# A change to a kernel

A Trainium2 kernel in raw Bass. Each change is traced through the code before it is run; then its result is given, and at the end why.

## The inputs

From the reference program:

~~~python
D_MODEL = 2048
BATCH = 1
SEQ = 512
DEPTH = 1
NSA_HEADS = 16
NSA_GROUPS = 4
NSA_HPG = NSA_HEADS // NSA_GROUPS
NSA_DIM = 64
NSA_WIDTH = NSA_HEADS * NSA_DIM
KV_WIDTH = NSA_GROUPS * NSA_DIM
N_KV_STREAMS = 6
CMP_BLOCK = 32
CMP_STRIDE = 16
CMP_HIDDEN = 256
SEL_BLOCK = 64
SEL_TOPK = 16
WINDOW = 512
QUERY_BLOCK = 128
SGU_GROUPS = 8
SGU_GROUP_DIM = 128
SGU_WIDTH = SGU_GROUPS * SGU_GROUP_DIM
SGU_CHUNK = 128
N_BRANCHES = 2
MEM_TOKENS = 256
MEM_HEADS = 4
MEM_DIM = 128
MEM_WIDTH = MEM_HEADS * MEM_DIM
FFN_HIDDEN = (8 * D_MODEL + 3 * 256 - 1) // (3 * 256) * 256
NORM_EPS = 1e-6
MASK_VALUE = -1e30
FORCED_SCORE = 1e6
IN_SPLITS = (NSA_WIDTH, N_KV_STREAMS * KV_WIDTH, NSA_HEADS * 3, SGU_WIDTH, SGU_WIDTH, N_BRANCHES * D_MODEL)
IN_WIDTH = sum(IN_SPLITS)
kernel_name = "hybrid_nsa_sgu_gated_block"
~~~

## The kernel

This version passes the check below. Parts that the changes do not touch are left out, as marked.

~~~python
import concourse.bass as bass
from concourse import mybir
from contextlib import ExitStack
F32 = mybir.dt.float32
F32R = mybir.dt.float32r
BF16 = mybir.dt.bfloat16
ACT = mybir.ActivationFunctionType
ALU = mybir.AluOpType
AX = mybir.AxisListType
P = 128
T = 512
TC = T // P
D = 2048
DK = D // P
MEM = 256
MC = MEM // P
HEADS, GROUPS, HD = 16, 4, 64
# ... lines 18 to 23 left out
FF = (8 * D + 3 * 256 - 1) // (3 * 256) * 256
FK = FF // P
PLAIN = 3
PAIRS = FK - PLAIN
HK, HT = DK // 2, T // 2
# ... lines 29 to 34 left out
KIB = 1024
# ... lines 36 to 53 left out
        self.first = prev is None
# ... lines 55 to 62 left out
    def at(self, p):
        return p // 2, p % 2
# ... lines 65 to 69 left out
NCP = 32
CMP, SEL, WIN = range(3)
# ... lines 72 to 109 left out
    at, left, spent = [], list(range(tiles)), 0
# ... lines 111 to 138 left out
def natural(p):
    return p % 2 == 1 or p == PAIRS - 1
def build(nc, x, mem, norm_mix_g, w_in, cmp_pe_k, cmp_k_w1, cmp_k_b1, cmp_k_w2, cmp_pe_v, cmp_v_w1,
# ... lines 142 to 146 left out
    with ExitStack() as ctx:
        def sem(name):
            return ctx.enter_context(nc.semaphore(name))
        base = (nc.sbuf_base + 63) // 64 * 64
        A = base + 32 * KIB
        B = A + 64 * KIB
        B2 = B + 32 * KIB
        C = B + 64 * KIB
        K = C + 40 * KIB
        def at(name, shape, dt, offset):
            return nc.alloc_sbuf_tensor_at(name, shape, dt, offset=offset)
# ... lines 158 to 192 left out
        oa_hi = at("oa_hi", [P, 8, T], F32R, B2)
        oa_lo = at("oa_lo", [P, 8, T], F32R, B2 + 16 * KIB)
# ... lines 195 to 206 left out
        pb = at("pb", [P, 2, T], F32, C + 12 * KIB)
        gate_in = at("gate_in", [P, 2, 2, T], F32, C + 16 * KIB)
        merged = at("merged", [P, 2, T], F32, C + 24 * KIB)
# ... lines 210 to 217 stand in the diff
        mv_rows = at("mv_rows", [P, MC, 512], F32, A + 20 * KIB)
        mq_t = at("mq_t", [P, MH, T], F32, A + 24 * KIB)
        m_prob = at("m_prob", [P, 3, MEM], F32, A + 32 * KIB)
# ... lines 221 to 226 left out
        ff = at("ff", [P, T], F32, C + 4 * KIB)
        raw_f = [at("raw_f0", [P, 2, 2, HK * P], F32, A), at("raw_f1", [P, 2, 2, HK * P], F32, base)]
        wf_hi = [at(f"wf_hi{i}", [P, HK, P], F32R, o) for i, o in enumerate((base + 16 * KIB, A + 16 * KIB, base + 20 * KIB))]
# ... lines 230 to 243 stand in the diff
        h_lo = at("h_lo", [P, 4, HT], F32R, C + 4 * KIB)
        h_sum = spare_lo[:, 0:4, HT:T]
        hs_lo, hs_hi = tok_lo[:, 0:4, HT:T], tok_lo[:, 4:8, HT:T]
        tail = (nc.sbuf_usable_end - 3 * KIB) // 64 * 64
        h_hi = at("h_hi", [P, 3, HT], F32R, tail)
        acc = at("acc", [P, TC, D], F32, B2)
# ... lines 250 to 256 left out
        h_first = [tok_hi[:, 0:8].rearrange("p (a b) t -> p a b t", b=4)[:, :, 2:4, 0:HT]] + \
                  [tok_lo[:, 4 * i:4 * i + 4, 0:HT].rearrange("p (m w) t -> p m w t", w=2) for i in range(2)] + \
                  [at(f"h_first{j}", [P, 2, 2, HT], F32R, A + (4 * j - 12) * KIB)[:] for j in range(3, 7)]
        h_full = [at(f"h_full{j}", [P, 4, 2, HT], F32R, o) for j, o in enumerate(
# ... lines 261 to 283 left out
        ffn_rms_bc = const("ffn_rms_bc", [P, T])
# ... lines 285 to 298 left out
        bank = [banks[:, b] for b in range(8)]
# ... lines 300 to 422 left out
        t_summed = sem("t_summed")
        t_hi_done = sem("t_hi_done")
        t_lo_done = sem("t_lo_done")
        f_landed = [sem("f_landed0"), sem("f_landed1")]
        sums_done = sem("sums_done")
        f_hi = sem("f_hi")
        f_lo = sem("f_lo")
        f_unit = sem("f_unit")
        p_kept = sem("p_kept")
        joined = sem("joined")
        z_silu = sem("z_silu")
        z_done = sem("z_done")
        blocks_kept, sums_kept = sem("blocks_kept"), sem("sums_kept")
        plain_back = sem("plain_back")
        h_landed = [sem(f"h_landed{i}") for i in range(4)]
        s1_copied = sem("s1_copied")
        s1_added = sem("s1_added")
# ... lines 440 to 444 left out
        block = ctx.enter_context(nc.Block())
        def wait(eng, s, value):
            if not isinstance(value, int) or value > 0:
                eng.wait_ge(s, value)
# ... lines 449 to 468 left out
            return (PH["mk"] if p < 4 else PH["mv"],) + PH["mk"].at(p % 4)
        UNITS = 7 * PAIRS
# ... lines 471 to 480 stand in the diff
        REST_AT = {7: 0, 8: 1, 9: 2, 10: 3}
        F0_ITEMS = 8 * PLAIN
        GRAN0 = [UNITS + sum(7 * OUT_H[c] // 2 for c, _ in OUT_RUNS[:cb]) for cb in range(len(OUT_RUNS) + 1)]
        GRANULES = [(cb, j, q) for cb, (c, _) in enumerate(OUT_RUNS) for j in range(7) for q in range(OUT_H[c] // 2)]
        def halves_of(cb):
            return OUT_H[OUT_RUNS[cb][0]] // 2
        def granule(cb, j, q=0):
            return GRAN0[cb] + j * halves_of(cb) + q
        def unit_end(cb, j):
            return granule(cb, j) + halves_of(cb)
# ... lines 491 to 506 stand in the diff
        W_LANDED = {}
        count = [*PH["end"].landed0, landed_pair(PAIRS - 1), landed_pair(PAIRS - 2)]
        for k, (cb, what) in enumerate(W_ORDER):
            before = count[k % 4]
            count[k % 4] += 16 * loads(cb)
            W_LANDED[cb, what] = k % 4, before, count[k % 4]
        def w_raw(cb, what):
            if cb == 0:
                return wo_first[what]
            return wo_raw[(4 * (cb - 1) + what) % 6][:, 0:2 * halves_of(cb)]
        def w_sum(tile, cb):
            return tile[:, 4 - 2 * halves_of(cb):4]
        W_FREE = {G0: 4, G1: 5, U0: 4, U1: 6}
# ... lines 520 to 546 left out
        fi_v = w_ffn_in[0].rearrange("(k p) n -> p k n", p=P)
# ... lines 548 to 551 left out
        def _(sp):
# ... lines 553 to 622 left out
            def blocks_out(n):
                sp.wait_ge(t_hi_done, HK + 2 * n + 1)
                sp.dma_start(h_dram[4:7, :, n, 0].rearrange("j p t -> p j t"), h_hi[:].bitcast(F32)).then_inc(blocks_kept, 16)
                sp.wait_ge(t_lo_done, HK + 2 * n + 1)
                sp.dma_start(h_dram[4:7, :, n, 1].rearrange("j p t -> p j t"), h_lo[:, 1:4].bitcast(F32)).then_inc(blocks_kept, 16)
            def sums_out(n):
                sp.wait_ge(t_hi_done, HK + 2 * n + 2)
                sp.dma_start(h_dram[0:4, :, n, 0].rearrange("j p t -> p j t"), hs_hi.bitcast(F32)).then_inc(sums_kept, 16)
                sp.wait_ge(t_lo_done, HK + 2 * n + 2)
                sp.dma_start(h_dram[0:4, :, n, 1].rearrange("j p t -> p j t"), hs_lo.bitcast(F32)).then_inc(sums_kept, 16)
            for p in range(PAIRS):
                if p == 1:
                    sp.wait_ge(split_done, PH["f0"].end())
                if p >= 2:
                    sp.wait_ge(f_lo, 7 * (p - 1))
# ... lines 638 to 643 stand in the diff
                    sums_out((p - 4) // 2)
            def weights_in(cb, what):
                c, b = OUT_RUNS[cb]
                f = 2 * OF * b + OF * W_COL[what]
                k, before, _ = W_LANDED[cb, what]
                if cb > 0:
                    q = 4 * (cb - 1) + what
                    if q >= 6:
                        old, kind = divmod(q - 6, 4)
                        sp.wait_ge(f_lo, unit_end(old + 1, W_FREE[kind]))
                    wait(sp, w_landed[k], before)
                for k0, k1, m in weight_rows(c):
                    n = hidden_tile(m, W_HALF[what])
                    sp.dma_start(w_raw(cb, what)[:, k0:k1], fo_v[:, n:n + 2 * (k1 - k0) - 1:2, f:f + OF]).then_inc(w_landed[k], 16)
            def s1_in(cb):
                c, b = OUT_RUNS[cb]
                f = 2 * OF * b + OF
                if cb > 0:
                    sp.wait_ge(f_lo, unit_end(cb - 1, 1))
                    sp.wait_ge(sums_done, w_sum_at(cb - 1, 2, halves_of(cb - 1) - 1))
                for k0, k1, m in weight_rows(c):
                    n = hidden_tile(m, 0)
                    sp.dma_start(w_sum(wo_s1, cb)[:, k0:k1], fo_v[:, n:n + 2 * (k1 - k0) - 1:2, f:f + OF]).then_inc(s1_copied, 16)
            def blocks_in(c, j):
                if c > 1 or c == 1 and j < 4:
                    sp.wait_ge(f_unit, unit_end(2 * c - 1, FREE_FIRST[j] if c == 1 else j))
                wait(sp, h_landed[j % 4], H_BEFORE[c, j])
                m0, dst = OUT_M0[c], h_full[j][:] if c else h_first[j]
                if (c, j) == (0, 0):
                    for m in range(OUT_H[0]):
                        sp.dma_start(dst[:, m].bitcast(F32), h_dram[BLOCK_OF[j], :, m]).then_inc(h_landed[0], 16)
                    return
                sp.dma_start(dst.bitcast(F32), h_dram[BLOCK_OF[j], :, m0:m0 + OUT_H[c]]).then_inc(h_landed[j % 4], 16)
            def plain_in(n, tile, swapped):
                for half in range(2):
                    at = 2 * (1 - swapped) + (1 - half if swapped else half)
                    sp.dma_start(h_rows[:, at], ff_dram[tile * P:(tile + 1) * P, half * HT:(half + 1) * HT]).then_inc(plain_back, 16)
            sp.wait_ge(f_lo, 7 * (PAIRS - 1))
            weights_in(0, G0)
            weights_in(0, U0)
            weights_in(0, U1)
            weights_in(0, G1)
            sp.wait_ge(f_unit, 7 * (PAIRS - 1) + 1)
            for j in range(3):
                blocks_in(0, j)
# ... lines 689 to 701 stand in the diff
            for cb, (c, b) in enumerate(OUT_RUNS):
                def next_blocks(j):
                    if b == 1 and c + 1 < len(OUT_H) and (c > 0 or j < 4):
                        blocks_in(c + 1, j)
                if cb == 1:
                    sp.wait_ge(blocks_kept, 32 * (PAIRS // 2))
                    plain_in(0, PLAIN - 1, True)
                if cb == 3:
                    blocks_out(PAIRS // 2)
# ... lines 711 to 714 left out
                if cb == 5:
                    blocks_out(PAIRS // 2 + 1)
                    sums_out(PAIRS // 2 + 1)
                if cb == 6:
                    sp.wait_ge(blocks_kept, 32 * (FK // 2))
                    sp.wait_ge(sums_kept, 32 * (FK // 2))
# ... lines 721 to 750 left out
        def _(pe):
# ... lines 752 to 763 left out
            def group(ph, i, u, hi, lo, n=T, m=P, extra=None, ready=None, low=None, free=None):
# ... lines 765 to 769 left out
                dst = bank[b][0:m, 0:n]
# ... lines 771 to 820 left out
            def first(i):
# ... lines 822 to 942 left out
            def token_rows(n):
                i, u = ph.at(n)
                b, k0 = divmod(n, 4)
                for q in range(4):
                    k = 4 * k0 + q
                    pe.wait_ge(split_done, ph.quarter(i, u) + q + 1)
                    for c in range(TC):
                        dst, rows = bank[4 * b + c][:], slice(c * P, (c + 1) * P)
# ... lines 951 to 976 left out
            def sgu_u(i):
                for u in range(2):
                    first = isinstance(i, int) and u == 0
# ... lines 980 to 986 left out
            def ab(i):
                for u in range(2):
                    for a, (h, l) in enumerate(((oa_hi, oa_lo), (ob_hi, ob_lo))):
                        wait(pe, banks_read, ph.group(i, u) + a - 1)
                        dst = bank[(ph.group0 + a) % 2][:]
# ... lines 992 to 1039 left out
            for step in range(M_STEPS):
# ... lines 1041 to 1059 left out
                first = qi == 0
# ... lines 1061 to 1086 left out
            for n in range(2 * PLAIN):
                i, u = ph.at(n)
                dst = bank[(ph.group0 + n) % 2][:]
                pe.wait_ge(banks_read, ph.group0 + n - 1)
                for q in range(4):
                    if n == 0:
                        pe.wait_ge(xg_lo, DK + 4 * q + 4)
                    quarter(ph, i, u, q, dst, *tok, q == 0, q == 3, 4 * q)
                    if n == 0 and q == 2:
                        pe.wait_ge(summed, 2 * DK)
                        for c in range(TC):
# ... lines 1098 to 1136 stand in the diff
                pe.wait_ge(*read_at(cb - 1, 5))
                wait(pe, rest_added, 2 * k + th)
                for t in range(2):
# ... lines 1140 to 1142 left out
            for g, (cb, j, q) in enumerate(GRANULES, UNITS):
                c, b = OUT_RUNS[cb]
                pe.wait_ge(f_lo, g + 1)
# ... lines 1146 to 1148 left out
                    pe.wait_ge(*(read_at(cb, 1) if j == 3 else read_at(cb - 1, 5 if j == 5 else 3)))
                if q == 0 and j in (2, 4, 6):
                    pe.wait_ge(*read_at(cb, j - 2))
# ... lines 1152 to 1158 stand in the diff
                    pe.wait_ge(rest_added, 2 * REST_AT[cb] + 2)
                h = (h_full if c else h_first)[j]
                for k in range(2):
                    for t in range(2):
                        dst = bank[bank_of(cb, j) + t]
                        hi, lo = (h[:, 2 * q + k, w, t * P:(t + 1) * P] for w in range(2))
                        last = k == 1 and q == halves_of(cb) - 1
                        pe.matmul(dst, hi, wo_hi[g % 3][:, k], start=STARTS[j] and q == 0 and k == 0, stop=False, skip_group_check=True)
                        pe.matmul(dst, lo, wo_hi[g % 3][:, k], start=False, stop=False, skip_group_check=True)
                        mm = pe.matmul(dst, hi, wo_lo[g % 3][:, k], start=False, stop=last, skip_group_check=True)
                mm.then_inc(f_unit, 1)
        @block.vector
        def _(dve):
            def split(ph, i, u, width=P, quarters=None):
                s = ph.slot(u)
                for q in quarters or range(ph.nq):
# ... lines 1175 to 1178 left out
                    src = raw[:, s, 4 * q:4 * q + 4, 0:width]
                    dve.tensor_copy(w_hi[:, q, :, 0:width], src).then_inc(hi_done, 1)
                    dve.wait_ge(hi_done, n + 1)
                    dve.tensor_tensor(w_lo[:, q, :, 0:width], src, w_hi[:, q, :, 0:width].bitcast(F32), ALU.subtract).then_inc(split_done, 1)
# ... lines 1183 to 1193 left out
            def low(ph, i, u, q):
# ... lines 1195 to 1197 left out
                dve.tensor_tensor(w_lo[:, q], raw[:, s, 4 * q:4 * q + 4], w_hi[:, q].bitcast(F32), ALU.subtract).then_inc(split_done, 1)
            dve.wait_ge(mem_landed[0], 16)
            dve.tensor_tensor_reduce(out=junk[:, 1], in0=mem_rows[:, 0], in1=mem_rows[:, 0], scale=1.0, scalar=0.0,
                                     op0=ALU.mult, op1=ALU.add, accum_out=ss[:, 0:1]).then_inc(mem_sq, 1)
# ... lines 1202 to 1244 left out
            def key_low(n):
                i, u = divmod(n, 2)
                src = bank[(PH["k"].group0 + n) % 2]
# ... lines 1248 to 1281 left out
            def query_low(hu):
                j, pr, qi = HALVES[hu]
                for e in range(2):
                    rows = slice(e * HD, (e + 1) * HD)
# ... lines 1286 to 1434 left out
            def square_sum(n):
                dve.wait_ge(squared, DK + n + 1)
                dve.wait_ge(summed, DK + n)
                dve.tensor_tensor(sumsq[:], sumsq[:], mo_sq[:, n % 2], ALU.add).then_inc(summed, 1)
            ph = PH["mo"]
            dve.wait_ge(sumsq_zero, 2)
            for n in range(DK):
                dve.wait_ge(quarters_done, ph.quarter0 + n + 1)
                dve.tensor_tensor(xt[:, n], xt[:, n], bank[MO_BANKS[n] if n < 4 else (ph.group0 + n) % 2][:], ALU.add).then_inc(banks_read, 1)
# ... lines 1444 to 1455 left out
            def token_sums(k):
# ... lines 1457 to 1465 left out
                dve.tensor_scalar(t[:, 2], a[:, HT:T], gk, None, ALU.mult).then_inc(t_summed, 1)
                dve.wait_ge(t_summed, 5 * k + 1)
                dve.scalar_tensor_tensor(out=t[:, 0], in0=a[:, 0:HT], scalar=gk, in1=t[:, 2], op0=ALU.mult, op1=ALU.subtract).then_inc(t_summed, 1)
                dve.wait_ge(t_summed, 5 * k + 2)
                dve.scalar_tensor_tensor(out=t[:, 1], in0=b[:, HT:T], scalar=gh, in1=t[:, 0], op0=ALU.mult, op1=ALU.add).then_inc(t_summed, 1)
                dve.scalar_tensor_tensor(out=t[:, 2], in0=b[:, HT:T], scalar=gh, in1=t[:, 2], op0=ALU.mult, op1=ALU.subtract).then_inc(t_summed, 1)
                dve.wait_ge(t_summed, 5 * k + 4)
                dve.scalar_tensor_tensor(out=t[:, 3], in0=b[:, 0:HT], scalar=gh, in1=t[:, 1], op0=ALU.mult, op1=ALU.subtract).then_inc(t_summed, 1)
            def token_low(k):
                dve.wait_ge(t_hi_done, k + 1)
# ... lines 1476 to 1499 stand in the diff
                n, q = divmod(item, 4)
                low(PH["f0"], *PH["f0"].at(n), q)
                if item == 8:
                    inverse(1, ffn_rms_bc)
                    dve.wait_ge(norm_root, 3)
                    dve.reciprocal(rstd[:], ss[:]).then_inc(norm_inv, 1)
                if item % 8 == 0 or item == F0_ITEMS - 1:
# ... lines 1507 to 1509 left out
                    dve.tensor_tensor(gated[:], ffn_rms_bc[:], bank[PH["f0"].group(i, 0) % 2][:], ALU.mult).then_inc(banks_read, 1)
                if item - 1 in T_AT:
                    token_low(T_AT[item - 1])
# ... lines 1513 to 1522 stand in the diff
            def out_source(cb, j, q):
                if j == 1:
# ... lines 1525 to 1527 left out
                return w_raw(cb, {0: G0, 4: U0, 5: G1, 6: U1}[j])[:, 2 * q:2 * q + 2]
            def out_low(g):
                dve.wait_ge(f_hi, g + 1)
                dve.tensor_tensor(wo_lo[g % 3][:], out_source(*GRANULES[g - UNITS]), wo_hi[g % 3][:].bitcast(F32), ALU.subtract).then_inc(f_lo, 1)
            def landed(cb, what):
                k, _, value = W_LANDED[cb, what]
                dve.wait_ge(w_landed[k], value)
# ... lines 1535 to 1541 stand in the diff
                    dve.wait_ge(sums_done, w_sum_at(cb, 1, 0))
                else:
                    dve.wait_ge(s1_added, s1_at(cb))
                landed(cb, G0)
                dve.wait_ge(f_lo, unit_end(cb - 1, 3) if cb else UNITS)
                dve.tensor_tensor(out_source(cb, 2, q), out_source(cb, 1, q), out_source(cb, 0, q), ALU.subtract).then_inc(sums_done, 1)
            def out_sum4(cb, q):
                landed(cb, G1)
                dve.wait_ge(f_lo, granule(cb, 2, q) + 1)
                dve.tensor_tensor(out_source(cb, 3, q), out_source(cb, 2, q), out_source(cb, 5, q), ALU.subtract).then_inc(sums_done, 1)
            def out_sum3(cb, q):
                landed(cb, U0)
                dve.tensor_tensor(out_source(cb, 4, q), out_source(cb, 0, q), out_source(cb, 4, q), ALU.subtract).then_inc(sums_done, 1)
            def blocks_low(n):
                dve.wait_ge(t_hi_done, HK + 2 * n + 1)
                dve.wait_ge(t_summed, 5 * HK + 3 * n + 3)
                dve.tensor_tensor(h_lo[:, 1:4], h_rows[:, 1:4], h_hi[:].bitcast(F32), ALU.subtract).then_inc(t_lo_done, 1)
            def block_sums_low(n):
                dve.wait_ge(t_hi_done, HK + 2 * n + 2)
                dve.tensor_tensor(hs_lo, h_sum, hs_hi.bitcast(F32), ALU.subtract).then_inc(t_lo_done, 1)
            def evacuate(cb, j):
                b = bank_of(cb, j)
                dve.wait_ge(f_unit, unit_end(cb, j))
                if j in (3, 4, 5):
                    dve.wait_ge(*read_at(cb, {3: 2, 4: 1, 5: 0}[j]))
                if cb >= 2:
                    dve.wait_ge(*read_at(cb - 2, j))
# ... lines 1569 to 1627 stand in the diff
                dve.wait_ge(x_turned, DK + 2 * k + th + 1)
                dve.wait_ge(*read_at(cb, 3 if th else 1))
                for t in range(2):
                    a = dve.scalar_tensor_tensor(out=acc[:, 2 * th + t, f:f + OF], in0=bank[6 + t], scalar=ss[:, 2 * th + t:2 * th + t + 1],
                                                 in1=acc[:, 2 * th + t, f:f + OF], op0=ALU.mult, op1=ALU.add)
                a.then_inc(rest_added, 1)
            def finish_scale(th):
                dve.wait_ge(squared, 2 * DK + 4 + 4 * (2 - th))
                dve.tensor_reduce(ss[:, 2 * th:2 * th + 2], y_part[:, 2 * th:2 * th + 2], AX.X, ALU.add).then_inc(summed, 1)
# ... lines 1637 to 1640 left out
                dve.tensor_tensor(y_scale[:, 2 * th:2 * th + 2], y_scale[:, 2 * th:2 * th + 2], rstd[:, 2 * th:2 * th + 2], ALU.mult).then_inc(rstd_done, 1)
            def finish_rows(c, th):
                dve.wait_ge(rstd_done, 1 + 2 * (2 - th))
                dve.wait_ge(final_g_landed, 16)
                dve.scalar_tensor_tensor(out=acc[:, c], in0=acc[:, c], scalar=y_scale[:, c:c + 1], in1=final_g_bc[:],
                                         op0=ALU.mult, op1=ALU.mult).then_inc(y_done, 1)
# ... lines 1647 to 1693 left out
        def _(act):
# ... lines 1695 to 1787 left out
            def cmp_streams(i):
                for u in range(2):
                    src = result(ph, i, u)
# ... lines 1791 to 1807 left out
            for n in range(4):
                i, u = divmod(n, 2)
                src = result(ph, i, u)
# ... lines 1811 to 1825 left out
            for n in range(4):
                i, u = divmod(n, 2)
                src = result(ph, i, u)
# ... lines 1829 to 1846 left out
            def exps(step):
# ... lines 1848 to 1855 left out
                for e, b in kinds:
                    n = NCP if b == CMP else (qi + 1) * P
                    own = 3 * e + b
                    dst = prob_c[:, hu % 2, e * NCP:(e + 1) * NCP] if b == CMP else prob[:, hu % 2, 2 * (b - 1) + e, 0:n]
# ... lines 1860 to 1918 left out
            def sgu_u(i):
                for u in range(2):
# ... lines 1921 to 1926 left out
                    src = result(ph, i, u)
# ... lines 1928 to 1942 left out
            def ab(i):
                for u in range(2):
                    n = i * 2 + u
                    src = result(ph, i, u, 0, 2)
# ... lines 1947 to 1950 left out
                    src = result(ph, i, u, 1, 4)
# ... lines 1952 to 1957 left out
            def wo(i):
                for u in range(2):
# ... lines 1960 to 1963 left out
                    act.activation(tok_hi[:, ds(n, 1), :], xt[:, ds(n, 1), :], ACT.Copy, scale=cols[:, ds(n + G_CROSS, 1)]).then_inc(xg_hi, 1)
# ... lines 1965 to 1985 left out
            def gained(n):
                act.wait_ge(banks_read, ph.group0 + n + 1)
                act.activation(tok_hi[:, n], xt[:, n], ACT.Copy, scale=cols[:, n + G_FFN:n + G_FFN + 1]).then_inc(xg_hi, 1)
# ... lines 1989 to 1992 left out
            for n in range(DK):
                p, q = divmod(n + 4, 4)
# ... lines 1995 to 2000 left out
            gained(DK - 1)
            def token_high(k):
# ... lines 2003 to 2015 stand in the diff
                act.wait_ge(banks_read, PH["f0"].group(i, 0) + 1)
                act.activation(gated[:], gated[:], ACT.Silu).then_inc(gate_silu, 1)
            def plain_up(i):
                src = result(PH["f0"], i, 1)
                wait(act, ff_done, i)
                act.activation(up[:], src[:], ACT.Copy).then_inc(banks_read, 1)
# ... lines 2022 to 2024 left out
            for item in range(4, F0_ITEMS):
                n, q = divmod(item, 4)
                high(PH["f0"], *PH["f0"].at(n), q)
                if item == 7:
                    root(1, ffn_rms_bc)
# ... lines 2030 to 2045 left out
            def blocks_high(n):
                act.wait_ge(z_done, min(2 * n + 2, PAIRS))
                wait(act, blocks_kept, 32 * n)
                act.activation(h_hi[:], h_rows[:, 1:4], ACT.Copy).then_inc(t_hi_done, 1)
            def block_sums_high(n):
                act.wait_ge(t_summed, 5 * HK + 3 * n + 3)
                wait(act, sums_kept, 32 * n)
                act.activation(hs_hi, h_sum, ACT.Copy).then_inc(t_hi_done, 1)
            def out_high(g):
                cb, j, q = GRANULES[g - UNITS]
                if j == 1:
                    if cb < 2:
                        act.wait_ge(sums_done, w_sum_at(cb, 1, 0))
                    else:
                        act.wait_ge(s1_added, s1_at(cb))
                    src = w_sum(wo_s1, cb)
                elif j in (2, 3):
                    act.wait_ge(sums_done, w_sum_at(cb, j, q))
                    src = w_sum(wo_s2, cb)
                else:
                    what = {0: G0, 4: U0, 5: G1, 6: U1}[j]
                    if j == 4:
                        act.wait_ge(sums_done, w_sum_at(cb, j, q))
                    k, _, value = W_LANDED[cb, what]
                    act.wait_ge(w_landed[k], value)
                    src = w_raw(cb, what)
                act.wait_ge(f_unit, g - 2)
                act.activation(wo_hi[g % 3][:], src[:, 2 * q:2 * q + 2], ACT.Copy).then_inc(f_hi, 1)
            def keep(cb, j):
                b = bank_of(cb, j)
                act.wait_ge(f_unit, unit_end(cb, j))
# ... lines 2077 to 2085 left out
            for p in range(PAIRS):
                r = p % 2
                def ahead(j):
                    g = 7 * p + j + 2
                    if g == 2:
                        act.wait_ge(quarters_done, PH["f0"].end())
                    if g < UNITS:
# ... lines 2093 to 2122 stand in the diff
                if q == 0 and j > 0 and cb < 2 and j - 1 in BY_ACT:
                    keep(cb, j - 1)
                if q == 0 and j == 0 and cb in (1, 2):
                    keep(cb - 1, 6)
                if UNITS < g < GRAN0[-1] - 2:
# ... lines 2128 to 2155 left out
        def _(pool):
# ... lines 2157 to 2176 left out
            for s in range(2):
                for g in range(GROUPS):
                    src = kv_src[:, s, g].rearrange("p (n k a) -> p a k n", k=8, a=2)[:, 0]
# ... lines 2180 to 2226 left out
            def ab(i):
                for u in range(2):
# ... lines 2229 to 2234 left out
                    pool.tensor_tensor(merged[:, u], pa[:, u], pb[:, u], ALU.add).then_inc(merge_done, 1)
                    pool.wait_ge(merge_hi_done, n + 1)
                    pool.tensor_tensor(act_lo[:, ds(n, 1), :], merged[:, u], act_hi[:, ds(n, 1), :].bitcast(F32), ALU.subtract).then_inc(merge_lo_done, 1)
# ... lines 2238 to 2241 left out
            def total(buf, sqr, n):
                pool.wait_ge(squared, n + 1)
                wait(pool, summed, n)
                pool.tensor_tensor(buf[:], buf[:], sqr, ALU.add).then_inc(summed, 1)
# ... lines 2246 to 2253 left out
            for i in range(PLAIN):
# ... lines 2255 to 2257 left out
                pool.tensor_tensor(ff[:], gated[:], up[:], ALU.mult).then_inc(ff_done, 1)
            def add_rows(cb):
                c, b = OUT_RUNS[cb]
                f = 2 * OF * b + OF
                pool.wait_ge(s1_copied, s1_at(cb))
                for k0, k1, m in weight_rows(c):
                    n = hidden_tile(m, 1)
                    pool.dma_start(w_sum(wo_s1, cb)[:, k0:k1], fo_v[:, n:n + 2 * (k1 - k0) - 1:2, f:f + OF], accum_op=ALU.add).then_inc(s1_added, 16)
            def block_sums(n):
                wait(pool, sums_kept, 32 * n)
                at = 5 * HK + 3 * n
                pool.tensor_tensor(h_sum[:, 0:2], h_rows[:, 1:4:2], h_rows[:, 0:1].broadcast_to([P, 2, HT]), ALU.subtract).then_inc(t_summed, 1)
                pool.wait_ge(t_summed, at + 1)
                pool.tensor_tensor(h_sum[:, 2], h_rows[:, 3], h_sum[:, 0], ALU.add).then_inc(t_summed, 1)
                pool.wait_ge(t_summed, at + 2)
                pool.tensor_tensor(h_sum[:, 3], h_rows[:, 2], h_sum[:, 2], ALU.subtract).then_inc(t_summed, 1)
            for p in range(PAIRS):
                n = p // 2
# ... lines 2276 to 2289 stand in the diff
                    pool.wait_ge(plain_back, 32 if cb == 3 else 96)
                    block_sums(PAIRS // 2 + cb // 2 - 1)
                add_rows(cb)
# ... lines 2293 to 2314 left out
~~~

## The check

Each version is built for the chip and then run in the instruction-level simulator with its race detector on. The run must end, and the outputs must be finite and agree with the reference within bounds. A version can fail by a data race, a semaphore race, a deadlock, NaN or inf, wrong values, a read of memory that it has not written, or a refusal by the build. The simulator fills memory that was never written with NaN and refuses most reads of bytes that still belong to an earlier tile. The race detector takes semaphore waits and drains, with what follows from them, as order. Queue order serves between TensorE's matmuls and transposes, except in the row-tile case below; on another engine it does not order a compute instruction's write after an earlier compute instruction's read, whatever the distance. It also counts as data races, when nothing orders them, two engines on one PSUM bank and 32-partition quadrant, reads included; two matmuls from different row tiles of one tiling mode into one bank and quadrant; and two Pool instructions in which different Q7 cores both read or both write the same 16 partitions, the cores being counted from each operand's start partition. A wait on an engine's compute instruction covers its earlier compute instructions. Most reads of SBUF or PSUM bytes last written under another tensor's name are refused, padding included.

## Change 1, to the kernel above

~~~diff
--- before.py
+++ after.py
@@ -210,8 +210,8 @@
         xt = at("xt", [P, DK, T], F32, B)
         x_cols = at("x_cols", [P, 2, TC, P], F32, C)
         sq = at("sq", [P, 2, T], F32, C + 4 * KIB)
-        tok_hi = at("tok_hi", [P, DK, T], F32R, B2)
-        tok_lo = at("tok_lo", [P, DK, T], F32R, C + 8 * KIB)
+        tok_hl = at("tok_hl", [P, 2, 10 * KIB], F32R, B2 - 8 * KIB)
+        tok_hi, tok_lo = (tok_hl[:, w, 2 * KIB:].rearrange("p (k t) -> p k t", t=T) for w in range(2))
         mo_hi = at("mo_hi", [P, MH, T], F32R, A)
         mo_lo = at("mo_lo", [P, MH, T], F32R, A + 8 * KIB)
         mk_t = at("mk_t", [P, MH, MEM], F32, A + 16 * KIB)
@@ -230,14 +230,15 @@
         wf_lo = [at(f"wf_lo{i}", [P, HK, P], F32R, o) for i, o in enumerate((base + 24 * KIB, A + 20 * KIB, base + 28 * KIB))]
         t_at = [(A + (24 + 8 * k) * KIB, A + (28 + 8 * k) * KIB) for k in range(5)] + \
                [(B + 4 * k * KIB, B + (16 + 4 * k) * KIB) for k in range(3)]
-        t_hi = [at(f"t_hi{k}", [P, 4, HT], F32R, t_at[k][0]) for k in range(HK)]
-        t_lo = [at(f"t_lo{k}", [P, 4, HT], F32R, t_at[k][1]) for k in range(HK)]
+        t_hl = [at(f"t_hl{k}", [P, 2, (t_at[k][1] - t_at[k][0]) // 4], F32R, t_at[k][0]) for k in range(HK)]
+        t_hi, t_lo = ([t_hl[k][:, w, 0:4 * HT].rearrange("p (a t) -> p a t", t=HT) for k in range(HK)] for w in range(2))
         t_sum = [at(f"t_sum{k}", [P, 4, HT], F32, t_at[k][1]) for k in range(HK)]
         s1 = at("s1", [P, HK * P], F32, B + 12 * KIB)
         s2 = at("s2", [P, HK * P], F32, B + 28 * KIB)
         spare_hi = at("spare_hi", [P, HK, T], F32, B2)
         spare_lo = at("spare_lo", [P, HK, T], F32, C + 8 * KIB)
-        p1, p5, u2, u3 = ([spare_hi[:, 2 * j + r, HT:T] for r in range(2)] for j in range(4))
+        corners = spare_hi[:, 0:4, HT:T].rearrange("p (c h) t -> p c h t", h=2)
+        p5 = spare_hi[:, 4:6, HT:T]
         z = at("z", [P, T], F32, C)
         z_up = at("z_up", [P, T], F32, C + 2 * KIB)
         h_rows = at("h_rows", [P, 4, HT], F32, C + 4 * KIB)
@@ -471,10 +472,10 @@
         def landed_pair(p):
             return 32 * (p // 2 + 1)
         def sum_at(j, p):
-            if j == 4:
-                return 4 * p + (5 if p + 1 < PAIRS else 4)
-            return j if p == 0 else 4 * p + (0, 2, 3)[j - 1]
-        U2, U3, C22, Z0, C21, C12, Z1 = range(1, 8)
+            if j < 3:
+                return j if p == 0 else 3 * p + 2
+            return 3 * p + (4 if j == 3 else 3)
+        C11, D22, C22, D12, JOIN, ZED, C21 = range(1, 8)
         def join_at(what, p):
             return 7 * p + what
         T_AT = {4 + 2 * k: k for k in range(HK)}
@@ -491,16 +492,16 @@
         SUM_ORDER = {1: 1, 2: 2, 4: 3, 3: 4}
         def w_sum_at(cb, j, q):
             if cb < 2:
-                return 4 * PAIRS + 4 * cb + SUM_ORDER[j]
-            return 4 * PAIRS + 8 + sum(3 * halves_of(k) for k in range(2, cb)) + (j - 2) * halves_of(cb) + q + 1
+                return 3 * PAIRS + 1 + 4 * cb + SUM_ORDER[j]
+            return 3 * PAIRS + 1 + 8 + sum(3 * halves_of(k) for k in range(2, cb)) + (j - 2) * halves_of(cb) + q + 1
         def loads(cb):
             return len(weight_rows(OUT_RUNS[cb][0]))
         def s1_at(cb):
-            return 16 * sum(loads(k) for k in range(2, cb + 1))
+            return 16 * (PAIRS - 1) + 16 * sum(loads(k) for k in range(2, cb + 1))
         G0, G1, U0, U1 = range(4)
         W_COL = (0, 0, 1, 1)
         W_HALF = (0, 1, 0, 1)
-        W_ORDER = [(0, G0), (0, U0), (0, U1), (0, G1), (1, U0), (1, U1), (1, G0), (1, G1), (2, G0), (2, G1)]
+        W_ORDER = [(0, G0), (0, U0), (0, U1), (0, G1), (2, G0), (2, G1), (1, U0), (1, U1), (1, G0), (1, G1)]
         for cb in range(1, len(OUT_RUNS) - 1):
             W_ORDER += [(cb + 1, G1)] * (cb > 1) + [(cb + 1, U0)] + [(cb + 2, G0)] * (cb + 2 < len(OUT_RUNS)) + [(cb + 1, U1)]
         w_landed = [raw_landed[0], raw_landed[1], f_landed[0], f_landed[1]]
@@ -638,6 +639,9 @@
                 for a in range(2):
                     col = a * FF + (PLAIN + p) * P
                     sp.dma_start(raw_f[p % 2][:, a].rearrange("p h (k n) -> p (h k) n", n=P), fi_v[:, :, col:col + P]).then_inc(f_landed[p % 2], 16)
+                if p > 0:
+                    sp.wait_ge(f_lo, 7 * (p - 1) + 2)
+                    sp.dma_start(s1[:].rearrange("p (k n) -> p k n", n=P), fi_v[:, 0:HK, FF + (PLAIN + p) * P:FF + (PLAIN + p + 1) * P]).then_inc(s1_copied, 16)
                 if p >= 3 and p % 2 == 1:
                     blocks_out((p - 3) // 2)
                 if p >= 4 and p % 2 == 0:
@@ -689,13 +693,13 @@
             sp.wait_ge(f_lo, UNITS)
             for j in range(3, 7):
                 blocks_in(0, j)
+            blocks_out(PAIRS // 2 - 1)
             sp.wait_ge(f_unit, UNITS - 1)
+            weights_in(2, G0)
+            weights_in(2, G1)
+            sp.wait_ge(f_unit, UNITS)
             for what in (U0, U1, G0, G1):
                 weights_in(1, what)
-            blocks_out(PAIRS // 2 - 1)
-            sp.wait_ge(f_unit, UNITS)
-            weights_in(2, G0)
-            weights_in(2, G1)
             sums_out(PAIRS // 2 - 1)
             for j in range(4, 7):
                 blocks_in(1, j)
@@ -1098,39 +1102,39 @@
                             pe.matmul(bank[5][:, c:c + 1], sumsq[:, c * P:(c + 1) * P], ones[:, 0:1], start=True, stop=True)
                         norm_total(sumsq, 2 * DK)
             pe.wait_ge(norm_root, 3)
-            def unit(p, j, dst, start, hi, lo):
-                g = 7 * p + j
+            def unit(p, pos, dst, start, both):
+                g = 7 * p + pos
                 pe.wait_ge(f_lo, g + 1)
                 w_h, w_l = wf_hi[g % 3], wf_lo[g % 3]
                 for k in range(HK):
                     last = k == HK - 1
-                    pe.matmul(dst, w_h[:, k], hi(k), start=start and k == 0, stop=False, skip_group_check=True)
-                    pe.matmul(dst, w_h[:, k], lo(k), start=False, stop=False, skip_group_check=True)
-                    mm = pe.matmul(dst, w_l[:, k], hi(k), start=False, stop=last, skip_group_check=True)
+                    pe.matmul(dst, w_h[:, k], both(k), start=start and k == 0, stop=False, skip_group_check=True)
+                    mm = pe.matmul(dst[:, 0], w_l[:, k], both(k)[:, 0], start=False, stop=last, skip_group_check=True)
                 mm.then_inc(f_unit, 1)
             def turned_sum(x):
-                return (lambda k: t_hi[k][:, x]), (lambda k: t_lo[k][:, x])
+                return lambda k: t_hl[k][:, :, x * HT:(x + 1) * HT]
             def token(half, rows):
-                return (lambda k: tok_hi[:, half * HK + k, rows * HT:(rows + 1) * HT]), (lambda k: tok_lo[:, half * HK + k, rows * HT:(rows + 1) * HT])
+                first = 2 * KIB + half * HK * T + rows * HT
+                return lambda k: tok_hl[:, :, first + k * T:first + k * T + HT]
             for p in range(PAIRS):
                 r = p % 2
-                bx, by, bz = (bank[2 * m + r][:, 0:HT] for m in (1, 2, 3))
-                wait(pe, joined, join_at(Z0, p - 2))
-                unit(p, 0, bz, True, *token(0, 0))
+                bx, by, bz = (bank[2 * m + r].rearrange("p (h t) -> p h t", h=2) for m in (1, 2, 3))
+                wait(pe, joined, join_at(C21, p - 2))
+                unit(p, 0, bx, True, token(0, 0))
                 if p == 0:
                     pe.wait_ge(t_lo_done, HK)
-                wait(pe, joined, join_at(C21, p - 2))
-                unit(p, 1, bx, True, *turned_sum(1))
-                wait(pe, joined, join_at(C12, p - 2))
-                unit(p, 2, by, True, *turned_sum(0))
-                pe.wait_ge(joined, join_at(U2, p))
-                unit(p, 3, bx, False, *turned_sum(2))
-                pe.wait_ge(p_kept, 2 * p + 1)
-                unit(p, 4, bz, False, *token(1, 0))
-                pe.wait_ge(joined, join_at(U3, p))
-                unit(p, 5, bx, False, *turned_sum(3))
-                pe.wait_ge(p_kept, 2 * p + 2)
-                unit(p, 6, by, False, *token(1, 1))
+                wait(pe, joined, join_at(D12, p - 2))
+                unit(p, 1, by, True, turned_sum(0))
+                pe.wait_ge(p_kept, 3 * p + 1)
+                unit(p, 2, bx, False, turned_sum(1))
+                wait(pe, joined, join_at(C11, p - 2))
+                unit(p, 3, bz, True, token(1, 0))
+                pe.wait_ge(p_kept, 3 * p + 3)
+                unit(p, 4, bx, False, turned_sum(2))
+                pe.wait_ge(p_kept, 3 * p + 2)
+                unit(p, 5, by, False, token(1, 1))
+                pe.wait_ge(joined, join_at(D22, p))
+                unit(p, 6, bx, False, turned_sum(3))
             def turn_rest(cb, th):
                 k = REST_AT[cb]
                 pe.wait_ge(rest_landed, 16 * (k + 1))
@@ -1152,7 +1156,9 @@
                 if q == 0 and j == 0 and cb > 1:
                     pe.wait_ge(*read_at(cb - 2, 6))
                 if (cb, j) == (0, 1):
-                    pe.wait_ge(joined, join_at(C12, PAIRS - 1))
+                    pe.wait_ge(joined, join_at(D12, PAIRS - 1))
+                if (cb, j) == (1, 0):
+                    pe.wait_ge(joined, join_at(C21, PAIRS - 1))
                 if cb in REST_AT and q == 0 and j in (2, 4):
                     turn_rest(cb, j // 2 - 1)
                 if cb in REST_AT and q == 0 and j == 5:
@@ -1476,24 +1482,26 @@
                 dve.tensor_tensor(t_lo[k][:], t_sum[k][:], t_hi[k][:].bitcast(F32), ALU.subtract).then_inc(t_lo_done, 1)
             def block(p, row, col):
                 return raw_f[p % 2][:, row, col]
-            def sum1(p):
-                wait(dve, f_lo, 7 * (p - 1) + 3)
+            def sum1():
+                dve.wait_ge(f_landed[0], landed_pair(0))
+                dve.tensor_tensor(s1[:], block(0, 1, 0), block(0, 1, 1), ALU.add).then_inc(sums_done, 1)
+            def sum2(p):
+                wait(dve, f_lo, 7 * p - 1)
                 dve.wait_ge(f_landed[p % 2], landed_pair(p))
-                dve.tensor_tensor(s1[:], block(p, 1, 0), block(p, 1, 1), ALU.add).then_inc(sums_done, 1)
-            def sum2(p):
-                wait(dve, f_lo, 7 * p)
-                dve.wait_ge(sums_done, sum_at(1, p))
+                if p == 0:
+                    dve.wait_ge(sums_done, sum_at(1, 0))
+                else:
+                    dve.wait_ge(s1_added, 16 * p)
                 dve.tensor_tensor(s2[:], s1[:], block(p, 0, 0), ALU.subtract).then_inc(sums_done, 1)
             def sum3(p):
-                dve.wait_ge(sums_done, sum_at(1, p))
                 dve.tensor_tensor(block(p, 1, 0), block(p, 0, 0), block(p, 1, 0), ALU.subtract).then_inc(sums_done, 1)
             def sum4(p):
-                dve.wait_ge(f_lo, 7 * p + 2)
+                dve.wait_ge(f_lo, 7 * p + 3)
                 dve.wait_ge(sums_done, sum_at(2, p))
                 dve.tensor_tensor(s2[:], s2[:], block(p, 0, 1), ALU.subtract).then_inc(sums_done, 1)
             def unit_low(g):
-                p, j = divmod(g, 7)
-                src = (block(p, 0, 0), s2[:], s1[:], block(p, 1, 0), block(p, 0, 1), block(p, 1, 1), s2[:])[j]
+                p, pos = divmod(g, 7)
+                src = (block(p, 0, 0), s1[:], s2[:], block(p, 0, 1), block(p, 1, 0), s2[:], block(p, 1, 1))[pos]
                 dve.wait_ge(f_hi, g + 1)
                 dve.tensor_tensor(wf_lo[g % 3][:].rearrange("p k n -> p (k n)"), src, wf_hi[g % 3][:].rearrange("p k n -> p (k n)").bitcast(F32), ALU.subtract).then_inc(f_lo, 1)
             for item in range(4, F0_ITEMS):
@@ -1513,10 +1521,9 @@
                 if item in T_AT:
                     token_sums(T_AT[item])
                 if item == F0_ITEMS - 3:
-                    sum1(0)
+                    sum1()
                 if item == F0_ITEMS - 2:
                     sum2(0)
-                    sum3(0)
                 if item == F0_ITEMS - 1:
                     unit_low(0)
             unit_low(1)
@@ -1535,7 +1542,7 @@
             def out_sum1(cb):
                 landed(cb, U0)
                 landed(cb, U1)
-                dve.wait_ge(f_lo, unit_end(0, 1) if cb else 7 * (PAIRS - 1) + 3)
+                dve.wait_ge(f_lo, unit_end(0, 1) if cb else 7 * (PAIRS - 1) + 2)
                 dve.tensor_tensor(out_source(cb, 1, 0), out_source(cb, 4, 0), out_source(cb, 6, 0), ALU.add).then_inc(sums_done, 1)
             def out_sum2(cb, q):
                 if cb < 2:
@@ -1569,59 +1576,74 @@
                 if cb in REST_AT and j >= 4:
                     dve.wait_ge(rest_added, 2 * REST_AT[cb] + 2)
                 dve.tensor_tensor(acc_at(cb, j), acc_at(cb, j), banks[:, b:b + 2], EVAC[j][2]).then_inc(banks_read, 1)
+            def block_sums(n):
+                dve.wait_ge(z_done, 2 * n + 2)
+                wait(dve, sums_kept, 32 * n)
+                at = 5 * HK + 3 * n
+                dve.tensor_tensor(h_sum[:, 0:2], h_rows[:, 1:4:2], h_rows[:, 0:1].broadcast_to([P, 2, HT]), ALU.subtract).then_inc(t_summed, 1)
+                dve.wait_ge(t_summed, at + 1)
+                dve.tensor_tensor(h_sum[:, 2], h_rows[:, 3], h_sum[:, 0], ALU.add).then_inc(t_summed, 1)
+                dve.wait_ge(t_summed, at + 2)
+                dve.tensor_tensor(h_sum[:, 3], h_rows[:, 2], h_sum[:, 2], ALU.subtract).then_inc(t_summed, 1)
+            def c21(p):
+                bx = bank[2 + p % 2]
+                dve.wait_ge(f_unit, 7 * p + 7)
+                dve.tensor_reduce(z_up[:, 0:HT] if natural(p) else z_up[:, HT:T], bx.rearrange("p (h t) -> p t h", h=2), AX.X, ALU.add).then_inc(joined, 1)
             for p in range(PAIRS):
                 r = p % 2
-                bx, by, bz = (bank[2 * m + r][:, 0:HT] for m in (1, 2, 3))
-                def ahead(j):
-                    g = 7 * p + j + 2
+                bx, by, bz = (bank[2 * m + r].rearrange("p (h t) -> p h t", h=2) for m in (1, 2, 3))
+                first, second = (0, 1) if natural(p) else (1, 0)
+                p1, u2 = corners[:, first], corners[:, second]
+                def ahead(pos):
+                    g = 7 * p + pos + 2
                     if g < UNITS:
                         unit_low(g)
                     else:
                         out_low(g)
+                if p > 0:
+                    c21(p - 1)
                 ahead(0)
+                sum4(p)
+                ahead(1)
+                sum3(p)
+                ahead(2)
                 if p >= 3 and p % 2 == 1:
                     block_sums_low((p - 3) // 2)
-                ahead(1)
-                dve.wait_ge(p_kept, 2 * p + 1)
-                dve.wait_ge(f_unit, 7 * p + 2)
-                dve.tensor_tensor(u2[r], p1[r], bx, ALU.add).then_inc(joined, 1)
-                if p + 1 < PAIRS:
-                    sum1(p + 1)
-                ahead(2)
-                sum4(p)
                 ahead(3)
+                if p >= 2 and p % 2 == 0:
+                    block_sums(p // 2 - 1)
+                dve.wait_ge(p_kept, 3 * p + 1)
                 dve.wait_ge(f_unit, 7 * p + 4)
-                dve.tensor_tensor(u3[r], p1[r], bx, ALU.add).then_inc(joined, 1)
-                dve.wait_ge(joined, join_at(U3, p))
-                dve.wait_ge(p_kept, 2 * p + 2)
+                dve.tensor_tensor(p1, p1, bz, ALU.add).then_inc(joined, 1)
+                ahead(4)
+                if p >= 2 and p % 2 == 0:
+                    blocks_low(p // 2 - 1)
+                dve.wait_ge(p_kept, 3 * p + 2)
+                dve.wait_ge(f_unit, 7 * p + 5)
+                dve.tensor_tensor(p5, bx, p5, ALU.subtract).then_inc(joined, 1)
+                dve.wait_ge(joined, join_at(D22, p))
                 if p == 0:
                     dve.wait_ge(ff_done, PLAIN)
                 wait(dve, z_done, p)
-                first, second = (slice(0, HT), slice(HT, T)) if natural(p) else (slice(HT, T), slice(0, HT))
-                dve.tensor_tensor(z_up[:, second], u3[r], p5[r], ALU.subtract).then_inc(joined, 1)
-                ahead(4)
-                if p >= 2 and p % 2 == 0:
-                    blocks_low(p // 2 - 1)
-                dve.wait_ge(f_unit, 7 * p + 5)
-                dve.tensor_tensor(z[:, first], ffn_rms_bc[:, 0:HT], bz, ALU.mult).then_inc(joined, 1)
+                dve.tensor_tensor(z_up[:, second * HT:second * HT + HT], p5[:, 0], p5[:, 1], ALU.add).then_inc(joined, 1)
+                ahead(5)
                 if p + 1 < PAIRS:
                     sum2(p + 1)
                 else:
                     out_sum1(0)
-                ahead(5)
+                dve.wait_ge(p_kept, 3 * p + 3)
                 dve.wait_ge(f_unit, 7 * p + 6)
-                dve.tensor_tensor(z_up[:, first], p1[r], bx, ALU.add).then_inc(joined, 1)
-                if p + 1 < PAIRS:
-                    sum3(p + 1)
+                dve.tensor_tensor(u2, u2, by, ALU.subtract).then_inc(joined, 1)
+                dve.wait_ge(joined, join_at(D12, p))
+                dve.tensor_tensor(z[:].rearrange("p (c t) -> p c t", c=2), corners[:, :, 0], corners[:, :, 1], ALU.add).then_inc(joined, 1)
                 if p == PAIRS - 1:
                     out_sum2(0, 0)
                 ahead(6)
                 if p == PAIRS - 1:
                     out_sum3(0, 0)
-                dve.wait_ge(f_unit, 7 * p + 7)
-                dve.tensor_tensor(u2[r], u2[r], by, ALU.subtract).then_inc(joined, 1)
-                dve.wait_ge(joined, join_at(C12, p))
-                dve.tensor_tensor(z[:, second], u2[r], ffn_rms_bc[:, HT:T], ALU.mult).then_inc(joined, 1)
+                dve.wait_ge(joined, join_at(JOIN, p))
+                dve.tensor_tensor(z[:], z[:], ffn_rms_bc[:], ALU.mult).then_inc(joined, 1)
+            c21(PAIRS - 1)
             def add_rest(cb, th):
                 k = REST_AT[cb]
                 f = 2 * OF * OUT_RUNS[cb][1] + OF * (k // 2)
@@ -2003,13 +2025,15 @@
                 act.wait_ge(t_summed, 5 * k + 5)
                 act.activation(t_hi[k][:], t_sum[k][:], ACT.Copy).then_inc(t_hi_done, 1)
             def unit_high(g):
-                p, j = divmod(g, 7)
+                p, pos = divmod(g, 7)
                 raws = raw_f[p % 2]
-                src = (raws[:, 0, 0], s2[:], s1[:], raws[:, 1, 0], raws[:, 0, 1], raws[:, 1, 1], s2[:])[j]
-                if j in (0, 4, 5):
+                src = (raws[:, 0, 0], s1[:], s2[:], raws[:, 0, 1], raws[:, 1, 0], s2[:], raws[:, 1, 1])[pos]
+                if pos == 0:
                     act.wait_ge(f_landed[p % 2], landed_pair(p))
-                else:
-                    act.wait_ge(sums_done, sum_at({1: 2, 2: 1, 3: 3, 6: 4}[j], p))
+                elif pos == 1 and p > 0:
+                    act.wait_ge(s1_added, 16 * p)
+                elif pos not in (3, 6):
+                    act.wait_ge(sums_done, sum_at({1: 1, 2: 2, 4: 3, 5: 4}[pos], p))
                 wait(act, f_unit, g - 2)
                 act.activation(wf_hi[g % 3][:].rearrange("p k n -> p (k n)"), src, ACT.Copy).then_inc(f_hi, 1)
             def plain_gate(i):
@@ -2093,30 +2117,34 @@
                         unit_high(g)
                     else:
                         out_high(g)
+                bx, by = (bank[2 * m + r].rearrange("p (h t) -> p h t", h=2) for m in (1, 2))
+                first, second = (0, 1) if natural(p) else (1, 0)
                 ahead(0)
-                act.wait_ge(f_unit, 7 * p + 1)
-                wait(act, joined, join_at(C21, p - 2))
-                act.activation(p1[r], bank[6 + r][:, 0:HT], ACT.Copy).then_inc(p_kept, 1)
-                ahead(1)
                 if p == 0:
                     plain_store(PLAIN - 1)
                 if p > 0:
-                    act.wait_ge(joined, join_at(Z1, p - 1))
+                    act.wait_ge(joined, join_at(ZED, p - 1))
                     act.activation(z[:], z[:], ACT.Silu).then_inc(z_silu, 1)
+                act.wait_ge(f_unit, 7 * p + 1)
+                wait(act, joined, join_at(JOIN, p - 1))
+                act.activation(corners[:, first], bx, ACT.Copy).then_inc(p_kept, 1)
+                ahead(1)
+                wait(act, joined, join_at(C22, p - 1))
+                act.wait_ge(f_unit, 7 * p + 2)
+                act.activation(p5, by, ACT.Copy).then_inc(p_kept, 1)
                 ahead(2)
                 act.wait_ge(f_unit, 7 * p + 3)
-                wait(act, joined, join_at(C22, p - 2))
-                act.activation(p5[r], bank[4 + r][:, 0:HT], ACT.Copy).then_inc(p_kept, 1)
+                act.activation(corners[:, second], bx, ACT.Copy).then_inc(p_kept, 1)
                 ahead(3)
                 if p >= 2 and p % 2 == 0:
                     blocks_high(p // 2 - 1)
                 ahead(4)
-                ahead(5)
                 if p >= 2 and p % 2 == 0:
                     block_sums_high(p // 2 - 1)
+                ahead(5)
                 ahead(6)
             out_high(UNITS + 2)
-            act.wait_ge(joined, join_at(Z1, PAIRS - 1))
+            act.wait_ge(joined, join_at(ZED, PAIRS - 1))
             act.activation(z[:], z[:], ACT.Silu).then_inc(z_silu, 1)
             LAST = len(OUT_RUNS) - 1
             for g, (cb, j, q) in enumerate(GRANULES, UNITS):
@@ -2276,14 +2304,17 @@
                 if p == 0:
                     pool.wait_ge(plain_kept, 16 * PLAIN)
                 wait(pool, blocks_kept, 32 * n)
+                if n > 0:
+                    pool.wait_ge(t_summed, 5 * HK + 3 * n)
+                if p + 1 < PAIRS:
+                    col = FF + (PLAIN + p + 1) * P
+                    pool.wait_ge(s1_copied, 16 * (p + 1))
+                    pool.dma_start(s1[:].rearrange("p (k n) -> p k n", n=P), fi_v[:, HK:DK, col:col + P], accum_op=ALU.add).then_inc(s1_added, 16)
                 pool.wait_ge(z_silu, p + 1)
                 pool.wait_ge(joined, join_at(C21, p))
                 pool.wait_ge(joined, join_at(C22, p))
                 at = 2 if natural(p) else 0
                 pool.tensor_tensor(h_rows[:, at:at + 2].rearrange("p a t -> p (a t)"), z[:], z_up[:], ALU.mult).then_inc(z_done, 1)
-                if p % 2 == 1:
-                    pool.wait_ge(z_done, p + 1)
-                    block_sums(n)
             pool.wait_ge(z_done, PAIRS)
             for cb in range(2, len(OUT_RUNS)):
                 if cb in (3, 5):
~~~

### Trace

1. The hunks, in order.
 - tok_hi/tok_lo become views of `tok_hl` [P, 2, 10 KiB elements] at B2-8 KiB. t_hi/t_lo become views of `t_hl[k]`. p1, p5, u2, u3 become `corners` and `p5`, in spare_hi.
 - `sum_at`, the join names, `w_sum_at`, `s1_at` and W_ORDER are renumbered.
 - SP loads the first half of s1 by DMA (s1_copied); Pool adds the second half (s1_added).
 - SP's tail order changes: weights 2 before weights 1.
 - PE units use a two-part moving operand of N=512, and new waits.
 - DVE: sums, joins, c21, and block_sums moved here from Pool.
 - ACT: unit_high, three keeps per pair, and the order of Silu.
 - Pool: accumulate DMA, without block_sums.

2. Addresses. B2 = B+32 KiB and C = B+64 KiB, so C = B2+32 KiB. tok_hl starts at B2-8 KiB with a row of 10 Ki elements, or 40 KiB. Half 0 from element 2 Ki starts at B2-8+8 = B2; half 1 starts at B2-8+40+8 = B2+40 = C+8 KiB. Both match the old addresses. Each view has 8 Ki elements = 16·512, so the rearrange with t=512 gives k=16. tok_hl ends at C+40 KiB = K. t_hl for k<5 has a distance of 4 KiB, 1024 elements = 4·HT. For k=5..7 the distance is 16 KiB, 4096 elements; half 1 starts at +16 KiB, as before, and the row ends at B+(4(k-5)+32) KiB. The operands slice only the used elements, so the overlaid middle is not accessed. Is a byte read under another name? t_hl is both written and read through its own views, as is tok_hl. `t_sum` at t_at[k][1] is written and read under its own name, then t_lo overwrites it, as before. h_sum, hs_hi and h_first[0] are views of spare_lo, tok_lo and tok_hi; h_first[0] to h_first[2] and hs still write and read the tok name. This closes.

3. spare_hi is [P, 8, T] at B2; corners is rows 0..3, columns HT..T, viewed [P,2,2,HT]; p5 is rows 4,5. h_first[0] uses tok_hi[:,0:8] columns 0:HT, so the columns are disjoint. But does PE read those bytes as tokens? `token(1,1)` has first = 2 Ki+8·512+256, rows 8..15, columns HT..T; `token(0,0)` has rows 0..7, columns 0..HT; `token(1,0)` has rows 8..15. Neither reads rows 0..7 at HT.., which the old p1 and u2 also used. On the tok_lo side, h_sum (rows 0..3, HT:T) and hs are unchanged. This closes.

4. Unit algebra. The array product now yields w_h·hi in half 0 and w_h·lo in half 1, with w_l·hi added to half 0; each output is the sum of the halves. The first matmul with start covers the whole 512-column bank, and `dst[:, 0]` accumulates half 0. The count of 512 fp32 fits one 2 KiB bank. Stop is set on half 0 only, with the group check skipped.

 Units: 0 is M1 = A11·B11 (bx, tokens 0,0); 1 uses s1 with turned 0 (by, P5); 2 uses s2 with turned 1 on top of bx; 3 is block(0,1) with token(1,0) in bz; 4 is block(1,0) after sum3 with turned 2 onto bx; 5 is s2 after sum4 with token(1,1) onto by; 6 is block(1,1) with turned 3 onto bx.
 Old joins: u2 = p1 + P6; u3 = u2+P7; z_up second = u3 - p5; z_up first = u3' + P4; C12 = p1+P6-(by = P5 + P3); C11 = P1+P2.
 Old: unit 3 used block(1,0) (sum3) with turned 2, unit 5 block(1,1) with turned 3, unit 6 s2 with token(1,1).
 New: corners[second] = bx after unit 2 = P1+P6 = u2; D22 = bx after unit 4 minus p5; C22 = its half sum; C21 = bx after unit 6; D12 = u2 - by after unit 5; C11 = p1 + bz. Old C21 = p1 + bx after units 1, 3 and 5, and new bx contains p1 already. The algebra agrees. Old by was (P5+P3) subtracted from u2; new by is the same.

5. Is p5 safe under D22? `p5 = bx - p5` in place, then z_up = p5[0]+p5[1] after joined D22. The next ACT write to p5 waits `joined C22(p-1)`. This closes. The next corners[first] write waits JOIN(p-1); corners[second] of p may be the same slot as the other side, but it follows on ACT after JOIN(p-1). JOIN is at 5, covering the read of corners. Closes.

6. Join counting per pair in DVE order: C11 (1), D22 (2), C22 (3), D12 (4), JOIN (5); ZED (6) is the z multiply; c21(p) at the head of p+1 is 7. Total 7. The wait `joined >= join_at(D22,p)` follows in order on one engine. Is z safe: JOIN writes z while Pool reads z of p-1: `wait(dve, z_done, p)` precedes it. z_up second and c21 are likewise: c21(p-1) runs at the head of p, writes z_up first of p-1; the last reader was Pool's z_done p-1, that is of pair p-2, waited in pair p-1 by `z_done, p-1`. Closes. z_up layout: C22 writes `second*HT`; natural writes c21 to 0:HT where first=0. They agree.

7. Bank hazards. bx of p (bank 2+r) is read by ACT keep 1 after unit 0 and written by unit 2, gated by `p_kept 3p+1`; unit 4 is gated by 3p+3, unit 6 by D22. Does unit 2's gate cover the read? p_kept increments at the keep's completion, yes. by: unit 5 waits 3p+2, p5 kept. by of p-2 is released by D12(p-2) at unit 1. bz: C11(p-2). bx: C21(p-2). c21 waits f_unit 7p+7. Every read of bx, by and bz by DVE waits the f_unit of the last writer. ACT and DVE never read one bank together: keep 3 reads bx before unit 4, D22 after unit 4. Closes.
 At p=0 and 1, banks 2..7: the previous phase used norm and transposes in bank 5, bank 4.. for norm sums. Unit 0 formerly wrote bz (bank 6) first and unit 1 wrote bx second. The prior reader waits lie in `norm_root, 3` and left-out lines; bank 5 is by of p=1.

8. sums_done counts. sum1() =1, sum2(0)=2, pair 0: sum4(0), then sum3(0): 3, 4; then sum2(1)=5. sum_at(2,1)=3+2=5; sum_at(4,0)=3, sum_at(3,0)=4. sum_at(4,p)=3p+3: p=1 gives 6. Agrees. After p = PAIRS-1: 3·PAIRS+1. out_sum1 is then 3·PAIRS+2 = w_sum_at(0,1,0). Then out_sum2 and out_sum3 (SUM_ORDER 2, 3). Agrees.

9. Order of sum3 against readers of block(p,1,0): sum1 read it for p=0 on DVE; sum3 overwrites it without a wait on that read? Unit_low(1) waits f_hi, which follows sums_done. sum4 waits sums_done sum_at(2,0)=2, covering sum1 and its read. For p>0 only sum3 reads it. sum4 overwrites s2 in place after f_lo 7p+3, i.e. unit 2's low, done in ahead(0) (g = 7p+2). f_lo ≥ 7p+3 covers it, and f_lo covers ACT's high read via f_hi. sum3 reads block(0,0), unmodified. sum2(p+1) writes s2 after f_lo 7(p+1)-1 = 7p+6, unit 5's low: ahead(3) in pair p is g=7p+5. f_lo 7p+6 is met. Closes. The raw wait uses landed_pair(p+1).

10. s1 path: SP waits `f_lo, 7(p-1)+2`, unit 1 of p-1 done with s1 (high and low). For p=1, f_lo 2. sum2(0) also reads s1, earlier on DVE: f_lo 2 comes after, and a later instruction's wait covers earlier ones. For p=2: sum2(1) read s1 at pair 0, and f_lo 9 comes in pair 0's ahead(6) (g=8), after sum2(1). Closes. SP's s1_copied 16·p; Pool at pair p waits 16(p+1) and adds for p+1. sum2(p+1) waits s1_added 16(p+1).

11. Can this deadlock? Pool at iteration p waits `blocks_kept 32n` and t_summed before issuing the add for p+1; sum2(p+1) on DVE in pair p needs it. For p=2, n=1: blocks_kept 32 needs SP's blocks_out(0), issued by SP at p=3 under `p >= 3 and p % 2 == 1`. SP at p=3 has waited `f_lo, 7·2`=14 and now `f_lo, 7·2+2`=16 before blocks_out(0). f_lo 16 is unit 1 of pair 2 (g=15), done in pair 1's ahead(6). SP then issues s1 for pair 3 and blocks_out(0), which waits t_hi_done HK+1 and t_lo_done HK+1. Those come from blocks_high(0) at ACT pair 2 after ahead(3), and blocks_low(0) at DVE pair 2 after ahead(4), which precede sum2(3) in DVE pair 2. blocks_kept 32 then lets Pool go. Pool also waits t_summed 5HK+3 from DVE block_sums(0) in pair 2 after ahead(3). Both precede sum2(3) on DVE. block_sums(0) needs z_done 2, Pool's pair 1. Pool pair 1 needs C21(1), at DVE pair 2's head. Closes.
 In pair 2 before that point, `wait(dve, z_done, 2)` holds. ACT: Silu of p-1 runs after ahead(0), waiting ZED(p-1). Keep 1 follows JOIN(p-1). DVE's ahead(0) of p needs f_hi 7p+3, from ACT's ahead(0), before the Silu. Closes.

12. Does Pool at odd p=3 stall? n=1, already satisfied. DVE pair 3 has block_sums_low(0) waiting t_hi_done HK+2, from ACT block_sums_high(0) in pair 2; it waits t_summed 43. Closes. Also sums_out(0) on SP at p=4 after s1 for p=4 is issued; block_sums(1) at DVE pair 4 waits sums_kept 32, needing sums_out(0): SP at p=4 waits f_lo 7·3=21 and 23, met in pair 2/3. Then `blocks_out`... fine. At p=4, Pool's add for pair 5 waits blocks_kept 64 from SP p=5, which needs f_lo 30, pair 3's end. Closes.

13. Pool writes h_rows for pair 2n only after t_summed 5HK+3n: block_sums(n-1) read h_rows in its three ops. h_rows reads by ACT blocks_high and DVE blocks_low are covered by blocks_kept. For the tail, plain_in overwrites h_rows after `blocks_kept`; block_sums(last) in the tail is Pool's own local function, still defined. The last in-loop block_sums is n=PAIRS//2-1 at p = 2n+2, which needs p ≤ PAIRS-1. 14. PAIRS: FF = 22·256 = 5632, FK = 44, PAIRS = 41. So the last p is 40, where block_sums(19) runs on DVE, and the Pool tail takes 20 and 21. Pool's own `block_sums` waits sums_kept 640 first, and DVE's h_sum reads precede sums_out(19). The single t_summed sequence thus passes from DVE to Pool in order.

15. The tail. weights_in(2, G0/G1) use wo_raw 4 and 5; cb 1 uses 0..3. Formerly 0..3 followed unit 5 (turned 3) and 4, 5 followed unit 6 (token 1,1). Now unit 5 is token(1,1) and unit 6 is turned(3), and the two waits swap accordingly. W_ORDER changes the same way: 2G0, 2G1, 1U0, 1U1, 1G0, 1G1 on k = 0,1,2,3,0,1, matching SP's issue order, so each `before` value counts DMAs already issued. The wo_raw addresses are left out. blocks_out(19) now precedes the f_unit wait; its blocks_high and blocks_low precede p=40's C22, with no dependence on later SP work.

16. Output banks. rest and j=5 use banks 6,7; the even j alternate by cb, and j=1,3 share a pair. (0,1) now waits only D12(40), which frees banks 4 and 6 but not bank 2. Does (0,1) use bank 2? `bank_of` is left out; the new (1,0) wait on C21(40) matches banks 2,3 belonging to the even chain of odd cb. The printed waits are consistent. acc overlays corners from B2: DVE waits JOIN(40) before ZED, and ACT waits ZED(40) before its output loop, so corners is read by then.

17. out_sum1(0) overwrites s1's place after f_lo 7·40+2, unit 1's low, and out_sum2(0) waits f_lo UNITS, past unit 5's s2. SP's s1_copied and Pool's s1_added both total 16·40 in the loop, which is `16 * (PAIRS - 1)` in s1_at. Legality: the PSUM reads by tensor_reduce and tensor_tensor take one PSUM input each, and the accumulate DMA is issued from Pool, which the Trainium skill requires.

18. Forecast. No fault follows from the printed lines. The riskiest new access is Pool's accumulating DMA into s1 behind SP's copy. It is closed by `pool.wait_ge(s1_copied, 16 * (p + 1))` before it, `s1_added` waits on both readers, and SP's `f_lo` wait before the next copy. The residual doubt lies in the unseen bank_of and wo_raw lines. The version is expected to pass.

Verdict before the run: it passes the check (chance of passing: 77 in 100).

### Result

The version failed with a semaphore race.

~~~text
SemaphoreRace: SP (I-1057) increments semaphore 229:f_landed0 from 672 to 688 and is not ordered after Activation (I-25248)'s wait for it >= 672, which can be met by SP (I-1046) (incremented it to 656), SP (I-1047) (incremented it to 672) and also by SP (I-1047) (incremented it to 672) and this update: on hardware the wait may pass after either.
~~~

## Trying a fix

`f_landed0` stands at 672 = `landed_pair(40)` once both loads of pair 40 land; `w_landed[2]` is the same semaphore, so `weights_in(0, U1)` raises it to 688. With `cb == 0` that function waits for no earlier count. SP has only `f_lo` 280, unit 279's low part, issued by `ahead(4)` of pair 39. Before the change, `sum1(40)` waited for 672 ahead of that low part. Now DVE's first such wait is `sum2(40)`, after `ahead(5)`, and Activation's wait in `unit_high(280)` precedes only `f_hi` 281. Removing the per-pair `sum1` set it off. SP needs an order after the counted increments. `f_lo` 281 follows `f_hi` 281 and so that wait; this also covers `sum2(40)` and the `f_landed1` load of `(0, G1)`.

~~~diff
--- before.py
+++ after.py
@@ -683,5 +683,5 @@
                     at = 2 * (1 - swapped) + (1 - half if swapped else half)
                     sp.dma_start(h_rows[:, at], ff_dram[tile * P:(tile + 1) * P, half * HT:(half + 1) * HT]).then_inc(plain_back, 16)
-            sp.wait_ge(f_lo, 7 * (PAIRS - 1))
+            sp.wait_ge(f_lo, 7 * (PAIRS - 1) + 1)
             weights_in(0, G0)
             weights_in(0, U0)
~~~

`unit_low(280)` runs in DVE's pair 39 and needs nothing that SP issues afterwards, so the later wait makes no cycle, and `out_sum1(0)` still finds its loads in pair 40. No count or address moves. In the loop, `f_lo` 7(p-1) already follows unit 7(p-2), so earlier loads are ordered. The later weight loads wait for `before`. What remains is a second fault hidden by this one, likely in bank or buffer places resting on left-out lines. Chance of passing: 82 in 100.

The patched version passed the check.

The passing run confirms that `f_lo` 281 gives the missing order, and no second fault showed; the patched version was not run on a chip. The patch cures the fault. It holds back all four cb 0 loads until unit 280's low part, though `(0, G0)` and `(0, U0)` use `raw_landed` and could overlap it. A wait placed just before `weights_in(0, U1)` would leave those two loads at 280; that placement was not run, and the places of `wo_first` are in left-out lines.

## Why change 1 failed

Among DMA increments of one semaphore, an increment that a `>=` wait did not count must follow either that wait or the increments that it counted. Before the change, `sum1(p + 1)` stood ahead of `ahead(2)`, so the old guard gave the second. The Trainium skill's DMA page says that two in-flight DMAs sharing a semaphore can let a wait pass before data landed. A chip could thus read part of pair 40's blocks in `raw_f[0]` stale; not run.

The trace in hindsight. The false step is step 18: "No fault follows from the printed lines", with the doubt left to `bank_of` and `wo_raw`. Step 15's "matching SP's issue order, so each `before` value counts DMAs already issued" holds, but it stopped at issued and did not ask what had landed. No step visited `sp.wait_ge(f_lo, 7 * (PAIRS - 1))`, on which the cb 0 loads rest.

Step 9 saw the moved wait ("The raw wait uses landed_pair(p+1)") without asking who relied on its old place. The line `w_landed = [raw_landed[0], raw_landed[1], f_landed[0], f_landed[1]]` names the shared semaphore.

Step 18's risk was Pool's accumulating DMA into s1, and not the reused `f_landed0`.

To carry over. When a change moves a wait on a DMA semaphore to a later place, recount every later increment of that semaphore. Check, for each wait that does not count it, that the increment is still ordered after that wait or after the increments that the wait counts. Do so especially where the semaphore is reused for another stream without a wait on its earlier total.
